# A change to a kernel

A Trainium2 kernel in raw Bass. Each change is traced through the code before it is run; then its result is given, and at the end why.

## The inputs

From the reference program:

~~~python
D_MODEL = 1024
BATCH = 1
SEQ = 256
DEPTH = 2
MLA_HEADS = 8
MLA_NOPE = 64
MLA_ROPE = 32
MLA_V = 64
MLA_QK = MLA_NOPE + MLA_ROPE
MLA_Q_RANK = 256
MLA_KV_RANK = 128
ROPE_THETA = 10000.0
Q_BLOCK = 128
MOBA_HEADS = 8
MOBA_HEAD_DIM = 64
MOBA_W = MOBA_HEADS * MOBA_HEAD_DIM
MOBA_BLOCK = 256
MOBA_TOPK = 3
MOBA_Q_CHUNK = 16
S5_GROUP = 16
S5_GROUPS = D_MODEL // S5_GROUP
S5_STATE = 64
S5_CHUNK = 128
DT_MIN = 1e-3
DT_MAX = 1e-1
D_FF = 4 * D_MODEL
EPS = 1e-6
N_EVEN = (DEPTH + 1) // 2
N_ODD = DEPTH // 2
IN_SIZES = [MLA_Q_RANK, MLA_KV_RANK, MLA_ROPE, MOBA_W, MOBA_W, MOBA_W]
IN_COLS = sum(IN_SIZES)
IN_SPLITS = [int(v) for v in np.cumsum(IN_SIZES)[:-1]]
MIX_WIDTH = MLA_HEADS * MLA_V + MOBA_W
DEPTH_2 = 1
D_MIX = D_MODEL
CONV_CH = D_MIX // 2
CONV_GROUPS = 8
CONV_K = 3
N_HEADS = 8
N_KV_HEADS = 2
HEAD_DIM = 64
ATTN_WIDTH = N_HEADS * HEAD_DIM
KV_WIDTH = N_KV_HEADS * HEAD_DIM
IN_WIDTH = 3 * CONV_CH + ATTN_WIDTH + 2 * KV_WIDTH
WINDOW = 128
BLOCK = 128
def setup_inputs(seed=0):
    out = dict(first_inputs(seed))
    for name, value in second_inputs(seed + 1).items():
        if name != "x":
            out[name + "_2"] = value
    return out
def setup_inputs(seed=0):
    import zlib
    import numpy as np
    out = dict(_drawn_inputs(seed))
    spreads = {}
    factors = {'mix_norm_g': 5.642,
     'g_cq': 8.0,
     'g_ckv': 8.0,
     'g_qn_mla': 8.0,
     'g_kn_mla': 8.0,
     'g_qn_moba': 8.0,
     'g_kn_moba': 8.0,
     'lam_re': 64.0,
     'lam_im': 30.368,
     'log_dt': 34.544,
     'b_re': 40.392,
     'b_im': 41.152,
     'c_re': 42.0,
     'c_im': 40.736,
     'b_ada_2': 3.953,
     'norm1_g_2': 2.674,
     'q_norm_g_2': 8.0,
     'k_norm_g_2': 8.0,
     'sinks_2': 200.0,
     'rel_bias_2': 11.591,
     'conv_out_g_2': 102.439,
     'attn_out_g_2': 100.492,
     'norm2_g_2': 30.16,
     'ffn_norm_g': 4.872,
     'peer_wq_2': 3.788,
     'peer_keys_2': 3.868,
     'peer_u_2': 4.853,
     'peer_v_2': 3.876}
    for name, (base, spread) in spreads.items():
        noise = np.random.default_rng([zlib.crc32(name.encode()), seed]).standard_normal(out[name].shape)
        drawn = base * np.exp(spread * noise) if base else spread * noise
        out[name] = jnp.asarray(drawn.astype(out[name].dtype))
    for name, factor in factors.items():
        out[name] = (out[name] * factor).astype(out[name].dtype)
    return out
~~~

## The kernel

This version passes the check below. Parts that the changes do not touch are left out, as marked.

~~~python
import math
from contextlib import ExitStack
import concourse.bass as bass
from concourse import mybir
import numpy as np
ALU = mybir.AluOpType
ACT = mybir.ActivationFunctionType
AX = mybir.AxisListType
F32 = mybir.dt.float32
F32R = mybir.dt.float32r
U32 = mybir.dt.uint32
I32 = mybir.dt.int32
# ... lines 13 to 45 left out
def pair_rows():
    at, out = 0, []
    for first, last, width in ((0, 1, 16), (1, 4, 8), (4, 8, 4), (8, 16, 1)):
        out.append((first, last, width, at))
        at += (last - first) * width
# ... lines 51 to 96 left out
def build_in(ctx, nc, T, out):
# ... lines 98 to 118 left out
    turned = signal("turned")
    mm_done = signal("matmul_done")
    u_done = signal("up_units_done")
    bank = [signal(f"bank{i}_empty", Bank) for i in range(8)]
    hi_cut = signal("weights_hi")
    ahi_cut = signal("act_hi_cut")
# ... lines 125 to 135 left out
    shifted = signal("shifted")
# ... lines 137 to 161 left out
        ap = ar[p0:p1, off:off + n]
        if len(dims) == 2:
            ap = ap.rearrange("p (a b) -> p a b", a=dims[0])
        elif len(dims) == 3:
            ap = ap.rearrange("p (a b c) -> p a b c", a=dims[0], b=dims[1])
        return ap
    def sm(name, p1=128):
        o, n = SML[name]
        return ar[0:p1, OFF_SM + o:OFF_SM + o + n]
    def B(ap, shape):
        return ap.to_broadcast(list(shape))
    def pb(i, *dims):
        n = 1
        for d in dims:
            n *= d
        ap = ps[i][:, 0:n]
        if len(dims) == 2:
            ap = ap.rearrange("p (a b) -> p a b", a=dims[0])
        elif len(dims) == 3:
            ap = ap.rearrange("p (a b c) -> p a b c", a=dims[0], b=dims[1])
        return ap
    places = {}
    def stat(name, n):
        if name not in places:
            places[name] = sum(m for _, m in places.values()), n
            assert sum(m for _, m in places.values()) <= NST - 32
        o = OFF_ST + places[name][0]
        return ar[:, o:o + n]
    plan = []
    for j, n in enumerate((512, 512, 512, 416)):
        plan += [(f"w_in{j}", T[f"w_in{j}"][u], 2 * n, 2) for u in range(4)]
    plan += [("w_o", T["w_o"][u], UNIT, 2) for u in range(8)]
    for layer in range(2):
        plan += [(f"ff1_{layer}", T["w_ff1"][layer, u], UNIT, 2) for u in range(32)]
        plan += [(f"ff2_{layer}", T["w_ff2"][layer, u], UNIT, 2) for u in range(32)]
        if layer == 0:
            plan += [("w_glu", T["w_glu"][u], UNIT, 2) for u in range(16)]
    plan += [("w_qkv", T["w_qkv0"][u], UNIT, 2) for u in range(4)]
    plan += [("w_qkv", T["w_qkv1"][u], 512, 2) for u in range(4)]
    plan += [("w_conv", T["w_conv"][u], UNIT, 2) for u in range(12)]
    plan += [("w_out", T["w_out"][u], UNIT, 2) for u in (0, 2, 3, 4, 6, 1, 7, 5)]
    plan += [("peer_wq", T["peer_wq"][u], UNIT, 2) for u in range(16)]
    plan += [("peer_u", T["peer_u"][u], UNIT, 0) for u in range(128)]
    plan += [("peer_v", T["peer_v"][u], UNIT, 2) for u in range(128)]
    chunks = [(i, c) for i, x in enumerate(plan) for c in range(x[3])]
    end = {}
    for n, (i, _) in enumerate(chunks):
        end[plan[i][0]] = n + 1
    last_cut = {i: n for n, (i, _) in enumerate(chunks)}
    len_of = {name: sum(plan[i][0] == name for i, _ in chunks) for name in end}
    first_u = next(i for i, x in enumerate(plan) if x[0] == "peer_u")
    def raw(i):
        o = OFF_RING + (i % NRAW) * UNIT
        return ar[:, o:o + plan[i][2]]
    def raw_in(i):
        return ring_in[i % NRAW], 16 * (i // NRAW + 1)
    def raw_piece(n):
        i, c = chunks[n]
        w = plan[i][2] // plan[i][3]
        return raw(i)[:, c * w:(c + 1) * w]
    def cut_places(n):
        i, _ = chunks[n]
        w = plan[i][2] // plan[i][3]
        o = (n % NHL) * CUT
        return wh[:, o:o + w], wl[:, o:o + w]
    POOL_LOWS = (2, 5)
    ident = sm("ident")
    xr = V(OFF_XR, 2, 1024)
    hn = V(OFF_HN, 2, 1024)
    HH = hth[:, :].rearrange("p (a b) -> p a b", a=8)
    HL = htl[:, :].rearrange("p (a b) -> p a b", a=8)
    HQ = [(hth[:, 512 * q:512 * (q + 1)].rearrange("p (m t) -> p m t", m=2),
           htl[:, 512 * q:512 * (q + 1)].rearrange("p (m t) -> p m t", m=2)) for q in range(4)]
    HQB = act_hl[:, :].rearrange("p (h q m t) -> p q m h t", h=2, q=4, m=2)
    got_small, got_rest = (small_in, 16), (rest_in, 16)
    got_rank = (rank_in, 32)
    got_ssm = (ssm_in, 64)
    got_win = (win_in, 32)
    X_BANK = {0: (4, 5, 6, 7), 1: (4, 5, 6, 7), 3: (2, 3, 6, 7)}
    def scale_at(s):
        return V(OFF_HN + 1536 if s == 2 else OFF_SCR, 2, 128)
    def turned_x(s, k):
        return pb(X_BANK[s][k // 2], 2, 2, 128)[:, k % 2]
    def x_gain(s):
        return sm("mixg")[:, 0:8] if s == 0 else sm("ffng")[:, 4 * (s - 1):4 * (s - 1) + 8]
    RANK = 28800
    PROJ, QM, KV, KF, OO = 0, 3904, 5440, 7488, 9024
    QT1, KT1, QT2, KT2, SC = 11072, 13120, 15168, 17216, 19264
    proj = V(PROJ, 2, 1952)
    in_w = (512, 512, 512, 416)
    in_bank = (0, 2, 6, 0)
    cT = V(SC, 3, 256)
    qm = V(QM, 2, 768)
    kv = V(KV, 2, 1024)
    q4 = qm.rearrange("p t (h d) -> p t h d", h=8)
    kf4 = V(KF, 2, 8, 96)
    kr4 = proj[:, :, 384:416].rearrange("p t (a d) -> p t a d", a=1)
    kv4 = kv.rearrange("p t (h d) -> p t h d", h=8)
    qt1, kt1, qt2, kt2 = V(QT1, 8, 256), V(KT1, 8, 256), V(QT2, 8, 256), V(KT2, 8, 256)
    ATT_ST = 24576
    ident_r, mask_r = HH[:, 7, 0:128], HL[:, 7, :].rearrange("p (a b) -> p a b", a=2)
    SQ_MOBA, SQ_K, SQ_Q = (SC + 3072, SC + 3584), SC + 3072, SC + 4608
    def moba_rows(which, t):
        return proj[:, t, 416 + 512 * which:928 + 512 * which]
    less_sinks = stat("less sinks", 8)
    def unit(K, hs, t, qt, kt, d, v, o, bias=None, sink=None, kv_head=None):
        ks = hs if kv_head is None else (kv_head, kv_head)
        return dict(K=K, q=[qt[0:d, h, t * 128:(t + 1) * 128] for h in hs], k=[kt[0:d, h, 0:K] for h in ks],
                    v=v, o=o, bias=bias, sink=sink, less_sink=less_sinks[:, hs[0]:hs[0] + 2])
    units0 = []
    for fam in range(2):
        qt, kt, d = ((qt1, kt1, 96), (qt2, kt2, 64))[fam]
        for hp in range(4):
            for t in range(2):
                hs = (2 * hp, 2 * hp + 1)
                if fam == 0:
                    vv = [[kv4[:, kb, h, 64:128] for kb in range(2)] for h in hs]
                else:
                    vv = [[proj[:, kb, 1440 + 64 * h:1504 + 64 * h] for kb in range(2)] for h in hs]
                units0.append(unit(128 * (t + 1), hs, t, qt, kt, d, vv, [x[:, 4 * fam + hp, t * 128:(t + 1) * 128] for x in (HH, HL)]))
    pj2 = V(4096, 2, 768)
    WB = 16384
    wb = V(WB, 8, 256)
    CV, YC = 0, 14336
    cvT = V(CV, 12, 256)
    yT = V(YC, 4, 256)
    KT3, QT3 = 6144, 7168
    qt3, kt3 = V(QT3, 8, 256), V(KT3, 2, 256)
    oT2 = V(9216, 4, 256)
    units1 = []
    for hp in range(4):
        for t in range(2):
            so = OFF_SM + SML["sinks"][0] + 2 * hp
            kh = hp // 2
            units1.append(unit(128 * (t + 1), (2 * hp, 2 * hp + 1), t, qt3, kt3, 64,
                               [[pj2[:, kb, 640 + 64 * kh:704 + 64 * kh] for kb in range(2)]] * 2,
                               oT2[:, hp, t * 128:(t + 1) * 128], wb[:, 2 * hp:2 * hp + 2, 128 * (1 - t):256],
                               ar[:, so:so + 2], kh))
# ... lines 300 to 306 stand in the diff
                if n >= first[c] and (made[c] < 4 or n >= last[c]):
                    next(gens[c], None)
                    made[c] += 1
            yield
    class Attention:
        def __init__(self, units):
            n = len(units)
            self.units, self.n = units, n
            self.DN = V(ATT_ST, n, 2)
            self.NM = V(ATT_ST + 2 * n, n, 2)
            self.SE = V(ATT_ST + 4 * n, n, 2)
        def bank(self, u):
            return (6, 0, 1)[u % 3] if self.units[u]["bias"] is None else u % 2
        def s(self, u):
            return V(ATT_ST + 128 + 512 * (u % 5), 2, self.units[u]["K"])
        def p(self, u):
            return V(ATT_ST + 2688 + 512 * (u % 3), self.units[u]["K"] // 64, 128)
    mla_moba, window_att = Attention(units0), Attention(units1)
    N_STAGES = 9
    N_DRAIN = 6
    def att_steps(att, *stages):
        for step in range(att.n + N_STAGES - 1):
            for k, f in sorted(stages, key=lambda x: -x[0]):
                if 0 <= step - k < att.n:
                    f(step - k)
            yield
    head_banks = {}
    def head_bank(*key):
        if key not in head_banks:
            n = len(head_banks)
            head_banks[key] = 7 if key[0] == "moba" else (2, 3, 4, 5)[n % 4]
        return head_banks[key]
    modT = V(OFF_ST + NST - 32, 4, 8)
    gate_cols = stat("gate columns", 16)
    gb = V(OFF_GB, 1, 1024)
    ADA_PARTS = (2, 5, 0, 1, 3, 4)
    N_ADA = 48
    cond_rows, cond_bent = V(12288, 1024), V(13312, 1024)
    gate_wide = V(13312, 8, 128)
    def ada_slot(n):
        return V(8192 + 1024 * (n % 4), 1024)
    def ada_column(n):
        part, k = ADA_PARTS[n // 8], n % 8
        if n < 16:
            return gate_cols[:, n:n + 1]
        return modT[:, (0, 1, None, 2, 3)[part], k:k + 1]
    def ada_due(step):
        return min(N_ADA, 50 * (step + 1) // 64)
    GATE_WIDE, GATE_SPREAD, GATE_ADDED = {12: 0}, {13: 0}, {15: 0}
    last_gate = gate_cols[:, 8:16]
    SIN, SOUT, SOWN, SROT = 8192, 16384, 24576, 28672
    M_in = V(SIN, 32, 2, 128)
    M_out = V(SOUT, 32, 2, 128)
    M_own = V(SOWN, 32, 128)
    Er, Ei = V(SROT, 32, 64), V(OFF_GB, 32, 64)
    b5, c5 = V(SROT, 2, 32, 16), V(SROT + 1024, 2, 32, 16)
    TA, TB, SK, ST5 = 30720, OFF_SCR, 31232, 31360
    g5 = V(SOWN + 2048, 32, 16)
    masked_b = V(OFF_HN, 32, 2, 32)
    powers = [[V(SOWN + 1024 * w + 512 * ri, 8, 4, 16) for ri in range(2)] for w in range(2)]
    wide_b = V(SOWN + 2048, 8, 2, 128)
    i32, d_rows, g_rows = V(SK, 32), V(SK + 32, 32), V(SK + 64, 32)
# ... lines 369 to 442 left out
    def spread_steps():
# ... lines 444 to 446 left out
        for j in range(N_EARLY // 2, 64):
            for n in range(4):
# ... lines 449 to 478 left out
                if j == 63 and n == 2:
                    yield "first",
# ... lines 481 to 499 left out
    def tensor_program(e):
# ... lines 501 to 510 left out
        def chunk(name):
            n = at["n"]
            at["n"] += 1
            assert plan[chunks[n][0]][0] == name
            e.wait_ge(hi_cut.sem, n + 1)
            e.wait_ge(lo_cut.sem, n + 1)
            return cut_places(n)
        def norm(s):
# ... lines 519 to 521 left out
            for t in range(2):
                e.wait_ge(*diagonal["norm", s, t])
                for n in range(4):
# ... lines 525 to 529 left out
                    if t == 1:
                        ins.then_inc(*turned("norm", s, n))
        def norm_ready(s):
            waited = set()
            def wait(k):
                if k not in waited:
                    waited.add(k)
                    e.wait_ge(*(alo_pool if k in POOL_LOWS else alo_cut)["norm", s, k])
            return wait
        def turn_x(s, half, ready):
            for t in range(2):
                ready(t)
                for k in range(4 * half, 4 * half + 4):
# ... lines 543 to 545 left out
                    if t == 1 and k % 2 == 1:
                        ins.then_inc(*turned("x", s, k // 2))
# ... lines 548 to 554 left out
        def first_pair(name, ready, *use, between=None):
            def piece(o, c, k0, opens=True, closes=True):
                h, l = [x.rearrange("p (k n) -> p k n", k=4) for x in c]
                for kk in range(4):
                    k = k0 + kk
                    ready(k)
                    ins = three(o, (h[:, kk, :], l[:, kk, :]), (HH[:, k, :], HL[:, k, :]), k == 0 and opens,
# ... lines 562 to 577 left out
        def lin_tok(name, n, banks, ready, *use, ks=range(8), order=range(8)):
            for k in ks:
# ... lines 580 to 584 left out
                for t in range(2):
                    at_t = slice(t * 128, (t + 1) * 128)
                    ins = three(pb(banks[t], n), (HH[:, k, at_t], HL[:, k, at_t]), (h, l), k == order[0], k == order[7])
                ins.then_inc(*w_used())
                yield
        def lin_tok_by_tiles(name, n, banks, ready, *use, order, between):
# ... lines 591 to 593 left out
            for t in range(2):
                at_t = slice(t * 128, (t + 1) * 128)
                for i, k in enumerate(order[4:]):
# ... lines 597 to 599 left out
                    ins = three(pb(banks[t], n), (HH[:, k, at_t], HL[:, k, at_t]), pieces[i], False, i == 3)
                    if t == 1:
                        ins.then_inc(*w_used())
                    elif i == 3:
                        ins.then_inc(*mm_done(name, "first tile"))
                    if i % 2 == 1:
                        yield
        def lin_T(name, bk, half, ready, *use, tokens=256, begun=0):
            for c in range(begun, 2):
# ... lines 609 to 611 left out
                for kk in range(4):
                    k = 4 * c + kk
                    ready(k)
                    ins = three(pb(bk, 2, tokens)[:, half, :], (h[:, kk, :], l[:, kk, :]),
                                (HH[:, k, 0:tokens], HL[:, k, 0:tokens]), k == 0, k == 7)
                ins.then_inc(*w_used())
                yield
        def rank_norms():
            for _ in range(5):
                yield
            for t in range(2):
# ... lines 623 to 626 left out
                ins.then_inc(*turned("ranks", t))
# ... lines 628 to 647 left out
        def heads_T(src, nh, d, rows, *key):
            for b in range((nh + 3) // 4):
# ... lines 650 to 656 left out
                ins.then_inc(*turned("heads", key, b))
# ... lines 658 to 674 left out
        def attention(name, att, ready):
            def scores(u):
# ... lines 677 to 679 left out
                for h in range(2):
                    ins = mm(pb(bk, 2, c["K"])[:, h, :], c["q"][h], c["k"][h], h == 0 or c["bias"] is not None,
                             c["bias"] is not None)
                if c["bias"] is None:
# ... lines 684 to 688 left out
            def turn(u):
# ... lines 690 to 696 left out
                ins.then_inc(*turned(name, u))
# ... lines 698 to 799 left out
        def s5_tables():
            for _ in range(17):
                yield
            for r in range(4):
                e.wait_ge(*tab_a["wide b", r])
                for k in range(4):
# ... lines 806 to 808 left out
                    ins.then_inc(*turned("s5 in", r, k))
# ... lines 810 to 917 left out
        def window():
# ... lines 919 to 927 left out
            def ready(u):
# ... lines 929 to 934 left out
                if u == 0:
                    e.wait_ge(*win_p["bias"])
# ... lines 937 to 971 left out
        def pick():
            for t in (1, 0):
# ... lines 974 to 981 left out
                ins.then_inc(*turned("picked", t))
# ... lines 983 to 1006 left out
        def rows_of_h():
            e.wait_ge(*bank[7]["norm", 5])
            for n in range(4):
                bk, first, half = row_bank[n], 192 + 32 * (n // 2), n % 2
                bank[bk].take(e, "rows", n)
                for k in range(4):
                    for sg in range(4):
                        ins = mm(pb(bk, 4, 128)[32 * sg:32 * sg + 32, k, :], hT5[:, 4 * half + k, first:first + 32],
# ... lines 1015 to 1032 left out
        def down_T(name):
            for j in range(63):
                hi, both_parts = HQ[j % 4][0], HQB[:, j % 4]
                for m in range(2):
                    first = j == 0 and m == 0
                    if (j, m) in ROW_SUMS:
                        row_sums(*ROW_SUMS[j, m])
                    for hf in range(2):
# ... lines 1041 to 1043 left out
                        for b in ((0, 2, 3, 1) if first else range(4)):
                            k, cols = 4 * hf + b, slice(128 * b, 128 * b + 128)
                            if first:
                                bank[k].take(e, name)
                            mm(pb(k, 2, ND), h[:, cols], both_parts[:, m, :, 0:ND], first, False)
# ... lines 1049 to 1108 left out
        first = lin_tok("w_o", 512, (0, 1), mixed0, "w_o", 0)
        for n, _ in enumerate(steps):
            if n >= mla_moba.n + N_STAGES - 1 - 8 - N_DRAIN:
                next(first)
        run(first)
# ... lines 1114 to 1150 left out
                if n % 2 == 0:
                    gen = u_unit(j, n // 2)
                next(gen)
            elif what == "spread":
                s, = a
                oa, ob = one_hots(s)
                bk = 2 + s % 4
                e.wait_ge(*ones_v["a_and_b", s])
                e.wait_ge(*ones_p["b", s])
                if one_hot_by(s, 3) == "scalar":
                    e.wait_ge(*bent["b", s])
                bank[bk].take(e, "spread", s)
                for k in range(4):
                    ins = mm(pb(bk, 4, 128)[:, k, :], oa[:, k, :], ob[:, k, :], True, True)
                ins.then_inc(*mm_done("spread", s))
        down_T("peer_v")
        back_to_tokens()
        assert at["n"] == len(chunks)
    def vector_program(e):
        at = dict(n=0, cut=0, last=end["peer_wq"] - 1)
        def tt(o, a, b, op):
            return e.tensor_tensor(o, a, b, op)
        def ts(o, a, s1, s2, op0, op1=None):
            return e.tensor_scalar(o, a, s1, s2, op0, op1) if op1 is not None else e.tensor_scalar(o, a, s1, None, op0)
        def stt(o, a, s, b, op0, op1):
            return e.scalar_tensor_tensor(out=o, in0=a, scalar=s, in1=b, op0=op0, op1=op1)
        def chunk():
            cut_ahead()
            at["n"] += 1
        def cut_ahead():
            while at["cut"] <= min(at["n"] + AHEAD, at["last"]):
                n = at["cut"]
                hi, lo = cut_places(n)
                e.wait_ge(hi_cut.sem, n + 1)
                tt(lo, raw_piece(n), hi.bitcast(F32), ALU.subtract).then_inc(*lo_cut())
                at["cut"] += 1
        def low(o, src, hi, *event):
            e.wait_ge(*ahi_cut[event])
            tt(o, src, hi.bitcast(F32), ALU.subtract).then_inc(*alo_cut(*event))
        def low_x(s, ks):
            for k in ks:
                if k % 2 == 0:
                    e.wait_ge(*ahi_cut["x", s, k // 2])
                stt(HL[:, k, :].rearrange("p (t n) -> p t n", t=2), turned_x(s, k), x_gain(s)[:, k:k + 1],
                    HH[:, k, :].rearrange("p (t n) -> p t n", t=2).bitcast(F32), ALU.mult,
                    ALU.subtract).then_inc(*alo_cut("x", s, k))
        def mean_square(s):
            ss = stat(f"norm{s}", 3)[:, 0:2]
            e.wait_ge(*squared["norm", s])
            ts(ss, ss, 1.0 / 1024, EPS, ALU.mult, ALU.add).then_inc(*stats("norm_var", s))
        def inverse(s):
            ss = stat(f"norm{s}", 5 if s > 3 else 3)[:, 0:2]
            e.reciprocal(ss, ss).then_inc(*stats("norm_rs", s))
        def norm_scale(s, t):
            ss = stat(f"norm{s}", 5)[:, t:t + 1]
            e.wait_ge(*rooted["norm", s, t])
            e.reciprocal(ss, ss).then_inc(*stats("norm_rs", s, t))
            e.wait_ge(*stats["norm_rs", s, t])
            ts(scale_at(s)[:, t, :], ident, ss, None, ALU.mult).then_inc(*diagonal("norm", s, t))
        def half_mean(s, tiles):
            ss = stat(f"norm{s}", 5)[:, 2 + tiles.start:2 + tiles.stop]
            e.wait_ge(*squared["norm", s, "half"])
            ts(ss, ss, 1.0 / 1024, EPS, ALU.mult, ALU.add).then_inc(*stats("norm half", s))
        def norm(s, gain, shift):
            hT = V(20480, 8, 256)
            chunk()
            for k in range(8):
                if k % 2 == 0:
                    e.wait_ge(*turned["norm", s, k // 2])
                    ts(hT[:, k, :].rearrange("p (t n) -> p t n", t=2), pb(4 + k // 2, 2, 2, 128)[:, 0],
                       gain[:, k:k + 1], shift[:, k:k + 1], ALU.mult, ALU.add).then_inc(*shifted("norm", s, k))
                if k > 0 and k - 1 not in POOL_LOWS:
                    low(HL[:, k - 1, :], hT[:, k - 1, :], HH[:, k - 1, :], "norm", s, k - 1)
                if k in (0, 2, 4, 5):
                    chunk()
            low(HL[:, 7, :], hT[:, 7, :], HH[:, 7, :], "norm", s, 7)
        def lin_tok(done=None, begun=0, cut=0):
            for k in range(begun, 8):
                if k >= cut:
                    chunk()
                if k == 7 and done is not None:
                    done()
                yield
        def lin_T(cut=0):
            for k in range(2):
                if k >= cut:
                    chunk()
                yield
        def rank_norms():
            s4 = stat("ranks", 4)
            yield
            e.wait_ge(*squared["ranks"])
            ts(s4[:, 0:2], s4[:, 0:2], 1.0 / 256, EPS, ALU.mult, ALU.add)
            ts(s4[:, 2:4], s4[:, 2:4], 1.0 / 128, EPS, ALU.mult, ALU.add).then_inc(*stats("ranks_var"))
            yield
            e.wait_ge(*rooted["ranks"])
            e.reciprocal(s4, s4).then_inc(*stats("ranks_rs"))
            e.wait_ge(*stats["ranks_rs"])
            for t in range(2):
                ts(proj[:, t, 0:256], proj[:, t, 0:256], s4[:, t:t + 1], None, ALU.mult)
                ins = ts(proj[:, t, 256:384], proj[:, t, 256:384], s4[:, 2 + t:3 + t], None, ALU.mult)
            ins.then_inc(*scaled("ranks"))
            for _ in range(4):
                yield
            gc = ar[:, OFF_SM + SML["gcq"][0]:OFF_SM + SML["gcq"][0] + 3]
            for t in range(2):
                e.wait_ge(*turned["ranks", t])
                tt(cT[:, :, t * 128:(t + 1) * 128], pb(4 + t, 4, 128)[:, 0:3, :], B(gc.unsqueeze(2), [128, 3, 128]),
                   ALU.mult).then_inc(bank[4 + t].sem, 1)
        cosv = sm("cos").rearrange("p (t a d) -> p t a d", t=2, a=1)
        sinv = sm("sin").rearrange("p (t a d) -> p t a d", t=2, a=1)
        rtmp = [V(SC + 2048 + 256 * m, 2, 8, 16) for m in range(4)]
        def rope_parts(src, nh):
            return src[:, :, :, 0:16], src[:, :, :, 16:32], [r[:, :, 0:nh, :] for r in rtmp]
        def rope_products(src, nh, name):
            c, s = B(cosv, [128, 2, nh, 16]), B(sinv, [128, 2, nh, 16])
            x1, x2, m = rope_parts(src, nh)
            if name == "q":
                e.wait_ge(*roped["k"])
            tt(m[0], x1, c, ALU.mult)
            tt(m[1], x2, s, ALU.mult)
            tt(m[2], x1, s, ALU.mult)
            tt(m[3], x2, c, ALU.mult).then_inc(*roped(name, "products"))
        def rope_sums(src, nh, name):
            x1, x2, m = rope_parts(src, nh)
            e.wait_ge(*roped[name, "products"])
            tt(x1, m[0], m[1], ALU.subtract)
            tt(x2, m[2], m[3], ALU.add).then_inc(*roped(name))
        def heads_sum(n, d, sq_at, event):
            r = stat(f"heads {event}", n)
            e.wait_ge(*squared["heads", event])
            e.tensor_reduce(r, V(sq_at, n, d), AX.X, ALU.add).then_inc(*stats("heads_sum", event))
            e.wait_ge(*stats["heads_sum", event])
            ts(r, r, 1.0 / d, EPS, ALU.mult, ALU.add).then_inc(*stats("heads_var", event))
        def heads_scale(src, n, d, event):
            r = stat(f"heads {event}", n)
            e.wait_ge(*rooted["heads", event])
            e.reciprocal(r, r).then_inc(*stats("heads_rs", event))
            e.wait_ge(*stats["heads_rs", event])
            tt(src, src, B(r.unsqueeze(2), [128, n, d]), ALU.mult).then_inc(*scaled("heads", event))
        def scale_heads(src, n, d, sq_at, event):
# ... lines 1292 to 1328 left out
        def attention(name, att):
            def mask(u):
# ... lines 1331 to 1334 left out
                if c["bias"] is None:
                    e.tensor_reduce(nm, sp, AX.X, ALU.max, negate=True).then_inc(*masked(name, u))
                else:
                    if u >= 5:
                        e.wait_ge(*turned[name, u - 5])
                    if u == 0:
                        e.wait_ge(*gains["sinks"])
                    for h in range(2):
                        ins = e.tensor_tensor_reduce(sv[:, h, :], sp[:, h, :], c["bias"][:, h, :], -1.0,
# ... lines 1344 to 1359 left out
            def probs(u):
                bk = 2 + u % 2
                if u % 2 == 0 and name == "mixer0":
                    e.wait_ge(*turned[name, u])
# ... lines 1364 to 1366 left out
            def low_result(u):
                if name == "mixer0":
                    hi, lo = att.units[u]["o"]
                    e.wait_ge(*ahi_cut["mixed0", u])
# ... lines 1371 to 1425 left out
        def ada_end():
# ... lines 1427 to 1429 left out
            tt(last_gate, last_gate, sm("bgate"), ALU.add).then_inc(*ada_v("last gate"))
        def cut_pair(name, j, src):
            hi, lo = [x[:, :, 0:src.shape[2]] for x in HQ[j % 4]]
            low(lo, src, hi, name, j)
# ... lines 1434 to 1487 left out
        def s5_tables():
# ... lines 1489 to 1514 left out
            for ri in range(2):
                tt(b5[:, ri], b5[:, ri], g5, ALU.mult).then_inc(*tab_v("gain", ri))
                yield
            e.wait_ge(*tab_v["gain", 1])
# ... lines 1519 to 1573 left out
        def gelu_low(b):
            c = slice(2 * b, 2 * b + 2)
            e.wait_ge(*ahi_cut["glu", b])
            tt(HL[:, c, :], pb(6 + b % 2, 2, 256), HH[:, c, :].bitcast(F32),
               ALU.subtract).then_inc(bank[6 + b % 2].sem, 1)
        def s5():
# ... lines 1580 to 1594 left out
            def scan(b):
# ... lines 1596 to 1598 left out
                if b == 0:
                    e.wait_ge(*tab_p["first"])
# ... lines 1601 to 1626 left out
        def glu():
            first = end["w_glu"] - 32
# ... lines 1629 to 1651 left out
            assert first + 32 == at["n"]
# ... lines 1653 to 1672 left out
        def window():
            def heads(first, n):
                return pj2[:, :, first:first + 64 * n].rearrange("p t (a b) -> p t a b", a=n)
            def scale(n, event):
# ... lines 1677 to 1690 left out
            scale(2, "window k")
            yield
            scale(8, "window q")
# ... lines 1694 to 1696 left out
        def group_rms(c, src, gain, at_row):
# ... lines 1698 to 1706 left out
            for m in range(2):
                ins = stt(src[:, m, :], src[:, m, :], gain[:, m:m + 1], spread_r[:, m, :], ALU.mult, ALU.mult)
            ins.then_inc(bank[bk].sem, 1)
            yield
            low(HL[:, c:c + 2, :], src, HH[:, c:c + 2, :], "mixed1", c)
# ... lines 1712 to 1726 left out
        def pick(t):
# ... lines 1728 to 1738 left out
            for first, last, n, o in PAIR_ROWS:
                m = last - first
                ins = tt(CAND[:, :, o:o + m * n].rearrange("p h (a b) -> p h a b", a=m),
                         B(va[:, :, 0, first:last].unsqueeze(3), [128, 8, m, n]),
# ... lines 1743 to 1805 left out
            e.wait_ge(*turned["picked", t])
# ... lines 1807 to 1887 left out
        for ks, last in (((0,), 0), ((1,), 1), ((2, 3), 2), ((4, 5), 3)):
            low_x(0, ks)
            at["last"] = last
            cut_ahead()
        at["last"] = end["peer_wq"] - 1
# ... lines 1893 to 1944 left out
        for t in range(2):
            if t == 0:
                e.wait_ge(*mm_done["w_out", "first tile"])
# ... lines 1948 to 1981 left out
        for what, *a in spread_steps():
# ... lines 1983 to 1986 left out
            elif what == "cut":
                at["last"] = end["peer_wq"] + 1
                cut_ahead()
            elif what == "first":
# ... lines 1991 to 1995 left out
        at["last"] = len(chunks) - 1
# ... lines 1997 to 2005 left out
                e.wait_ge(*mm_done["out", t, hf])
                tt(xs, pb(b, 512), xs, ALU.add).then_inc(*x_added("peer", t, hf))
    def scalar_program(e):
        at = dict(n=0, cut=0, last=end["peer_wq"] - 1)
        def act(o, a, f, **k):
            return e.activation(o, a, f, **k)
        def copy(o, a):
            return e.activation(o, a, ACT.Copy)
        def chunk():
            cut_ahead()
            at["n"] += 1
        def cut_ahead():
            while at["cut"] <= min(at["n"] + AHEAD, at["last"]):
                n = at["cut"]
                i, c = chunks[n]
                if c == 0:
                    e.wait_ge(*raw_in(i))
                if n >= NHL:
                    e.wait_ge(w_used.sem, n - NHL + 1)
                copy(cut_places(n)[0], raw_piece(n)).then_inc(*hi_cut())
                at["cut"] += 1
        def cut_x(s, ks):
            for k in ks:
                if k % 2 == 0:
                    e.wait_ge(*turned["x", s, k // 2])
                ins = act(HH[:, k, :].rearrange("p (t n) -> p t n", t=2), turned_x(s, k), ACT.Copy,
                          scale=x_gain(s)[:, k:k + 1])
                if k % 2 == 1:
                    ins.then_inc(*ahi_cut("x", s, k // 2))
        def square(s, t, place):
            return act(place, xr[:, t, :], ACT.Square, accum_out=stat(f"norm{s}", 3)[:, t:t + 1])
        def squares(s, ready, places):
            for t in range(2):
                ready(t)
                ins = square(s, t, places[t])
            ins.then_inc(*squared("norm", s))
        def root(s, t):
            st = stat(f"norm{s}", 5)
            e.wait_ge(*squared["norm", s, t])
            e.wait_ge(*stats["eps" if s < 5 and t == 0 else "norm half", s])
            act(st[:, t:t + 1], st[:, t:t + 1], ACT.Sqrt, bias=st[:, 2 + t:3 + t],
                scale=1.0 / 1024).then_inc(*rooted("norm", s, t))
        def rows_roots(s, scratch, name):
            st = stat(f"norm{s}", 5)
            act(st[:, 4:5], sm("ones")[:, 0:1], ACT.Sqrt)
            e.wait_ge(*bank[2][name])
            e.wait_ge(*bank[3][name])
            act(V(scratch, 1024), xr[:, 0, :], ACT.Square, accum_out=st[:, 0:1]).then_inc(*squared("norm", s, 0))
            root(s, 0)
            e.wait_ge(*bank[4][name])
            act(V(scratch + 1024, 512), xr[:, 1, 0:512], ACT.Square,
                accum_out=st[:, 3:4]).then_inc(*squared("norm", s, "half"))
            e.wait_ge(*bank[5][name])
            act(V(scratch, 512), xr[:, 1, 512:1024], ACT.Square, accum_out=st[:, 1:2]).then_inc(*squared("norm", s, 1))
            root(s, 1)
        def half_squares(s, half, t, at):
            return act(V(20480 + 512 * (2 * half + t), 512), xr[:, t, 512 * half:512 * half + 512], ACT.Square,
                       accum_out=stat(f"norm{s}", 5)[:, at + t:at + t + 1])
        def norm(s, gain, shift):
            hT = V(20480, 8, 256)
            for _ in range(4):
                chunk()
# ... lines 2068 to 2075 stand in the diff
                else:
                    e.wait_ge(*bank[4 + k // 2]["norm", s])
                    copy(HH[:, k, :], hT[:, k, :]).then_inc(*ahi_cut("norm", s, k))
                if k == 4:
                    chunk()
        def lin_tok(done=None, begun=0, cut=0):
            for k in range(begun, 8):
                if k >= cut:
                    chunk()
                if k == 7 and done is not None:
                    done()
                yield
        def lin_T(cut=0):
            for k in range(2):
                if k >= cut:
                    chunk()
                yield
        def in_block(j, cut=0):
            n = in_w[j]
            def done():
                e.wait_ge(w_used.sem, end[f"w_in{j}"])
                if j == 3:
                    copy(ident_r, ident).then_inc(*copied("mask"))
                if j == 0:
                    e.wait_ge(*stats["norm_rs", 0])
                for t in range(2):
                    act(proj[:, t, 512 * j:512 * j + n], pb(in_bank[j] + t, n), ACT.Copy,
                        scale=stat("norm0", 3)[:, t:t + 1]).then_inc(bank[in_bank[j] + t].sem, 1)
            return lin_tok(done, cut=cut)
        def rank_norms():
            s4 = stat("ranks", 4)
            e.wait_ge(*bank[1]["in", 0])
            act(V(SC + 768, 256), proj[:, 0, 0:256], ACT.Square, accum_out=s4[:, 0:1])
            act(V(SC + 1024, 128), proj[:, 0, 256:384], ACT.Square, accum_out=s4[:, 2:3]).then_inc(*squared("ranks", 0))
            e.wait_ge(*squared["ranks", 0])
            act(V(SC + 768, 256), proj[:, 1, 0:256], ACT.Square, accum_out=s4[:, 1:2])
            act(V(SC + 1024, 128), proj[:, 1, 256:384], ACT.Square, accum_out=s4[:, 3:4]).then_inc(*squared("ranks"))
            yield
            e.wait_ge(*stats["ranks_var"])
            act(s4, s4, ACT.Sqrt).then_inc(*rooted("ranks"))
            yield
            yield
            yield
        def rank_rows():
            for hf in range(2):
                e.wait_ge(*mm_done["ukv", hf])
                for t in range(2):
                    bk = 6 * t + hf
                    copy(kv[:, t, hf * 512:(hf + 1) * 512], pb(bk, 512)).then_inc(bank[bk].sem, 1)
            s5_angles()
            chunk()
            for t in range(2):
                heads_root(8, ("moba", 0, t))
            e.wait_ge(*mm_done["uq"])
            for t in range(2):
                for hf in range(2):
                    bk = 2 + 2 * t + hf
                    copy(qm[:, t, hf * 384:(hf + 1) * 384], pb(bk, 384)).then_inc(bank[bk].sem, 1)
        def heads_square(src, n, d, sq_at, event):
            act(V(sq_at, n, d), src, ACT.Square).then_inc(*squared("heads", event))
        def heads_root(n, event):
            r = stat(f"heads {event}", n)
# ... lines 2138 to 2141 left out
        def scale_heads(src, n, d, sq_at, event, before=None):
# ... lines 2143 to 2150 left out
        def heads_T(nh, d, t, dst, gain, scaled_gain, *key):
            for b in range((nh + 3) // 4):
                bk = head_bank(*key, b)
                m = min(4, nh - 4 * b)
                e.wait_ge(*turned["heads", key, b])
                if scaled_gain is not None:
                    e.wait_ge(*gains[scaled_gain])
                act(dst[0:d, 4 * b:4 * b + m, t * 128:(t + 1) * 128],
                    ps[bk][0:d, 0:m * 128].rearrange("p (a b) -> p a b", a=m), ACT.Copy,
                    scale=gain).then_inc(bank[bk].sem, 1)
                yield
        def prepare():
            e.wait_ge(*roped["k"])
            e.wait_ge(*bank[7]["ukv"])
            for t in range(2):
                copy(kf4[:, t, :, 64:96], B(kr4[:, t, :, :], [128, 8, 32]))
                ins = copy(kf4[:, t, :, 0:64], kv4[:, t, :, 0:64])
# ... lines 2168 to 2197 left out
        def attention(name, att):
            def exps(u):
                c, sv, nm, bk = att.units[u], att.s(u), att.NM[:, u, :], att.bank(u)
                e.wait_ge(*masked[name, u])
                if c["bias"] is None and u >= 5:
                    e.wait_ge(*turned[name, u - 5])
                src = pb(bk, 2, c["K"]) if c["bias"] is None else sv
                for h in range(2):
                    ins = act(sv[:, h, :], src[:, h, :], ACT.Exp, bias=nm[:, h:h + 1],
                              scale=1.0 if c["bias"] is None else -1.0, accum_out=att.DN[:, u, h:h + 1])
# ... lines 2208 to 2211 left out
            def probs(u):
                bk = 2 + u % 2
                if u % 2 == 1 or name != "mixer0":
                    e.wait_ge(*turned[name, u])
                    if u >= 3:
                        e.wait_ge(*mm_done[name, "values", u - 3])
                    copy(att.p(u), pb(bk, att.units[u]["K"] // 64, 128)).then_inc(bank[bk].sem, 1)
            def result(u):
                bk = 4 + u % 2
                e.wait_ge(*mm_done[name, "values", u])
                if name == "mixer0":
                    copy(att.units[u]["o"][0], ps[bk][:, 0:128]).then_inc(*ahi_cut("mixed0", u))
                else:
                    copy(att.units[u]["o"], ps[bk][:, 0:128]).then_inc(bank[bk].sem, 1)
# ... lines 2226 to 2245 left out
        def cut_pair(name, j, src, ready):
# ... lines 2247 to 2249 left out
            copy(HQ[j % 4][0][:, :, 0:src.shape[2]], src).then_inc(*ahi_cut(name, j))
# ... lines 2251 to 2304 left out
        def s5_tables():
# ... lines 2306 to 2308 left out
            for ri in range(2):
                e.wait_ge(*tab_v["gain", ri])
                for g in range(2):
                    ins = act(masked_b[:, :, ri, 16 * g:16 * g + 16], b5[:, ri], ACT.Copy, scale=mask(g))
# ... lines 2313 to 2315 left out
            def spread(w, r, ri, g):
# ... lines 2317 to 2319 left out
                return act(dst, powers[w][ri], ACT.Copy, scale=mask(g, -1 if w == 0 and ri else 1))
            def m_in(r, k):
                e.wait_ge(*turned["s5 in", r, k])
                copy(M_in[:, 8 * r + 2 * k:8 * r + 2 * k + 2, :, :].rearrange("p q a b -> p (q a b)"),
# ... lines 2324 to 2326 left out
            for r in range(4):
# ... lines 2328 to 2342 left out
                if r > 0:
                    e.wait_ge(*turned["s5 in", r - 1, 3])
# ... lines 2345 to 2363 left out
            for k in range(2):
                bk = 6 + k
                e.wait_ge(*mm_done["s5 own", k])
                for q in range(4):
                    for jj in range(4):
                        ins = copy(M_own[32 * jj:32 * jj + 32, 16 * k + 4 * q:16 * k + 4 * q + 4, 32 * jj:128],
# ... lines 2370 to 2378 left out
        def s5_decay(b):
# ... lines 2380 to 2382 left out
            copy(decay[b % 2][:, :, 1:64],
                 B(trow(R4)[:, 8 * b:8 * b + 8].unsqueeze(2), [128, 8, 63])).then_inc(*tab_a("decay", b))
        def s5():
            def chunks_u(b):
                bk = 6 + b % 2
                e.wait_ge(*mm_done["s5_u", b])
                copy(chunk_u[:, 8 * b:8 * b + 8, :], pb(bk, 8, 64)).then_inc(bank[bk].sem, 1)
# ... lines 2390 to 2405 left out
        def gelu_high(b):
            e.wait_ge(*mm_done["s5_turned", b])
            copy(HH[:, 2 * b:2 * b + 2, :], pb(6 + b % 2, 2, 256)).then_inc(*ahi_cut("glu", b))
# ... lines 2409 to 2428 left out
        def qkv(j, n, begun=0):
            def done():
                e.wait_ge(w_used.sem, end["w_qkv"] - 8 * (1 - j))
                for t in range(2):
                    copy(pj2[:, t, 512 * j:512 * j + n], pb(2 * j + t, n)).then_inc(bank[2 * j + t].sem, 1)
            return lin_tok(done, begun)
        def conv():
            for j in range(6):
# ... lines 2437 to 2440 left out
                copy(cvT[:, 2 * j:2 * j + 2, :], pb(bk, 2, 256)).then_inc(bank[bk].sem, 1)
# ... lines 2442 to 2461 left out
        def group_rms(c, src, at_row, ready):
# ... lines 2463 to 2468 left out
            act(r, pb(bk, 8), ACT.Sqrt, bias=sm("eps")).then_inc(bank[bk].sem, 1)
# ... lines 2470 to 2474 left out
            copy(HH[:, c:c + 2, :], src).then_inc(*ahi_cut("mixed1", c))
        def pick():
            R3 = RIA[2].rearrange("p (h k) -> p h k", h=8)
            for t in (1, 0):
                for n in range(PICK_EXP[t]):
                    if t == 1 and n == PICK_ROWS - 2:
                        copy(part_h.rearrange("p k (a b) -> p k a b", a=8),
# ... lines 2482 to 2489 left out
        def scores(b):
            for t in (1, 0):
                bk = score_bank(t, b)
                e.wait_ge(*mm_done["key_scores", t, b])
                copy(scs[:, t, 4 * b:4 * b + 4, :], pb(bk, 4, 128)).then_inc(bank[bk].sem, 1)
        def one_hot(s):
# ... lines 2496 to 2498 left out
            for k in range(2, 4):
# ... lines 2500 to 2503 left out
                act(ob[:, k, :], iota, ACT.Abs, bias=nib[:, s, k - 2:k - 1]).then_inc(*bent("distance", s, k))
                e.wait_ge(*bent["distance", s, k])
                n = 4 * s + k
                ins = act(ob[:, k, :], ob[:, k, :], ACT.Relu, bias=gT[:, n:n + 1], scale=ng[:, s, k - 2:k - 1])
                if k == 3:
                    ins.then_inc(*bent("b", s))
        def copy_rest(waiting):
            for s, cols in waiting:
                if cols < 128:
# ... lines 2513 to 2515 left out
                    copy(X[:, cols:128, 4 * s:4 * s + 4], gv[:, cols:128, :]).then_inc(bank[bk].sem, 1)
# ... lines 2517 to 2532 left out
        def rows_of_h():
            e.wait_ge(*pick_v[("axis", 1, 14), 4, 1])
            for n in range(6):
                e.wait_ge(*mm_done["rows", n])
                half = slice(512 * (n % 2), 512 * (n % 2) + 512)
                copy(row_h[n // 2][:, half], pb(row_bank[n], 512)).then_inc(bank[row_bank[n]].sem, 1)
# ... lines 2539 to 2544 left out
        for k, last in ((0, 1), (2, 2), (4, 3)):
            cut_x(0, (k, k + 1))
            at["last"] = last
            cut_ahead()
        at["last"] = end["peer_wq"] - 1
# ... lines 2550 to 2614 left out
        for j in range(8):
# ... lines 2616 to 2619 left out
            copy(qp[:, 2 * j:2 * j + 2, :], pb(j % 2, 2, 256)).then_inc(bank[j % 2].sem, 1)
# ... lines 2621 to 2629 left out
        e.wait_ge(*turned["picked", 0])
        for h in range(2):
            ins = copy(hU[:, 4 * h:4 * h + 4, :], hT5[:, 4 * h:4 * h + 4, 0:ND])
# ... lines 2633 to 2640 left out
        for what, *a in spread_steps():
# ... lines 2642 to 2645 left out
            elif what == "cut":
                at["last"] = end["peer_wq"] + 1
                cut_ahead()
            elif what == "first":
# ... lines 2650 to 2658 left out
        at["last"] = len(chunks) - 1
        down("peer_v", 128, lambda j: X[:, 2 * j:2 * j + 2, :], ready)
        for k in range(8):
            e.wait_ge(*mm_done["down bank", k])
            act(row_out[:, k, 0:ND], pb(k, 2, ND)[:, 1, :], ACT.Copy,
                scale=last_gate[:, k:k + 1])
            act(row_out[:, k, ND:256], ps[k][:, 2 * ND:2 * ND + N_ROWS], ACT.Copy,
                scale=last_gate[:, k:k + 1]).then_inc(*copied("row_out", k))
# ... lines 2667 to 2672 left out
    def gpsimd_program(e):
# ... lines 2674 to 2676 left out
        def lows(s):
            hT = V(20480, 8, 256)
            for k in POOL_LOWS:
                e.wait_ge(*ahi_cut["norm", s, k])
                tt(HL[:, k, :], hT[:, k, :], HH[:, k, :].bitcast(F32), ALU.subtract).then_inc(*alo_pool("norm", s, k))
        def ts(o, a, s1, s2, op0, op1=None):
            return e.tensor_scalar(o, a, s1, s2, op0, op1) if op1 is not None else e.tensor_scalar(o, a, s1, None, op0)
# ... lines 2684 to 2783 left out
        e.wait_ge(*ahi_cut["mixed0", 15])
# ... lines 2785 to 2789 left out
        e.wait_ge(*turned["s5 in", 3, 3])
# ... lines 2791 to 2796 left out
        ins.then_inc(*tab_p("first"))
# ... lines 2798 to 2806 left out
        ins.then_inc(*win_p("bias"))
        e.wait_ge(*win_p["bias"])
# ... lines 2809 to 2896 left out
def _arrays(a):
# ... lines 2898 to 2911 left out
    sml["starts"] = np.broadcast_to(np.array([o + n * i for first, last, n, o in PAIR_ROWS for i in range(last - first)], f), (128, 16))
# ... lines 2913 to 2994 left out
~~~

## The check

Each version is built for the chip and then run in the instruction-level simulator with its race detector on. The run must end, and the outputs must be finite and agree with the reference within bounds. A version can fail by a data race, a semaphore race, a deadlock, NaN or inf, wrong values, a read of memory that it has not written, or a refusal by the build. The simulator fills memory that was never written with NaN and refuses most reads of bytes that still belong to an earlier tile.

## Change 1, to the kernel above

~~~diff
--- before.py
+++ after.py
@@ -300,7 +300,7 @@
     MIX_ORDER = (0, 1, 4, 5, 6, 7, 2, 3)
     GROUP_BANK = {0: 1, 2: 1, 4: 0, 6: 0}
     def groups(gens):
-        first, last = {4: 23, 0: 24, 6: 28, 2: 33}, {4: 29, 0: 28, 6: 32, 2: 37}
+        first, last = {0: 24, 4: 23, 6: 28, 2: 33}, {4: 29, 0: 28, 6: 32, 2: 37}
         made = {c: 0 for c in first}
         for n in range(40):
             for c in first:
@@ -2068,8 +2068,10 @@
             e.wait_ge(*gains[f"norm{s - 3}"])
             for k in range(8):
                 if k % 2 == 0:
+                    e.wait_ge(*turned["norm", s, k // 2])
+                    act(HH[:, k, :].rearrange("p (t n) -> p t n", t=2), pb(4 + k // 2, 2, 2, 128)[:, 0],
+                        ACT.Identity, bias=shift[:, k:k + 1], scale=gain[:, k:k + 1]).then_inc(*ahi_cut("norm", s, k))
                     e.wait_ge(*shifted["norm", s, k])
-                    copy(HH[:, k, :], hT[:, k, :]).then_inc(*ahi_cut("norm", s, k))
                     act(hT[:, k + 1, :].rearrange("p (t n) -> p t n", t=2), pb(4 + k // 2, 2, 2, 128)[:, 1],
                         ACT.Identity, bias=shift[:, k + 1:k + 2],
                         scale=gain[:, k + 1:k + 2]).then_inc(bank[4 + k // 2].sem, 1)
~~~

### Trace

1. Hunk 1 alters the insertion order of `first` in `groups` from 4, 0, 6, 2 to 0, 4, 6, 2, with the same numbers. It touches the order of group steps, hence banks 0 and 1 through `GROUP_BANK`. Hunk 2 alters the Scalar `norm` for even k. `HH[:, k, :]` is now made by `act(..., ACT.Identity, bias=shift, scale=gain)` from half 0 of bank 4+k//2 after `turned`. Its `ahi_cut` increment moves to that instruction, the wait on `shifted` now follows it, and the `copy` from `hT` is gone.

2. Hunk 1 by hand: `for c in first:` fixes the order at one n.
 - n=23: only group 4.
 - n=24: group 0 step 1, then group 4 step 2; before, the reverse.
 - n=27: group 0 makes its fourth step, and group 4 has 4 made and stands until 29.
 - n=28: group 0 goes on, group 6 starts.
 - n=33: group 2 starts.

 Could two groups swap uses of one bank? Groups 0 and 2 use bank 1, groups 4 and 6 use bank 0, so the swapped pair never shares a bank. The order among 0 and 2, and among 4 and 6, stays. `made` is keyed by c, so the step counts are unchanged. The callers of `groups` and parts of `group_rms` are left out. The printed lines show no fault here.

3. Hunk 2, operands. ScalarE may read PSUM and write SBUF. `gain[:, k:k + 1]` and `shift[:, k:k + 1]` are per-partition operands, and `e.wait_ge(*gains[f"norm{s - 3}"])` stands before the loop. The shape is 128 by 2 by 128 on both sides, as in the Vector `ts`. The count of `ahi_cut` increments is still one per k, in the same k order.

4. Hunk 2, values. Vector makes `hT = x*gain + shift`; Scalar makes the high part from the same formula, perhaps one rounding apart. The low part is `hT - HH`, so high plus low still restores `hT` if both are complete. No value fault follows from the rounding.

5. Hunk 2, overwriting `HH`. Could the earlier write hit a matmul still reading old `HH`? The Scalar waits on `turned["norm", s, k // 2]`, incremented by a TensorE instruction queued after the earlier matmuls. By the Trainium skill's TensorE page, matmuls complete in program order. Those readers are finished.

6. What did the removed order carry? Before: Vector writes `hT[:, k]` and increments `shifted`; Scalar waits on `shifted`, copies, increments `ahi_cut`. A waiter on `ahi_cut["norm", s, k]` thus also knew `hT[:, k]` was complete. Now the increment needs only `turned`.
 - k=0: `ahi_cut(0)` may land before Vector's `ts` into `hT[:, 0]` completes.
 - k=2: Scalar has waited on `shifted(0)`, not yet on `shifted(2)`, when `ahi_cut(2)` is issued.
 - k=6: likewise, only `shifted(4)` is behind it.

7. Who reads `hT` on that event? GpSimd `lows`, with `POOL_LOWS = (2, 5)`: `e.wait_ge(*ahi_cut["norm", s, k])`, then `tt(HL[:, k, :], hT[:, k, :], HH[:, k, :].bitcast(F32), ALU.subtract)`. For k=2 the bytes `hT[:, 2, :]` are written by Vector's `ts(...).then_inc(*shifted("norm", s, k))`. GpSimd waits on no `shifted`. Its printed chain is `turned(1)` on TensorE, then Scalar's Identity, then `ahi_cut(2)`; the Vector write of k=2 is in none of them. So a cross-engine read after write is left unordered. For k=5 the Scalar itself writes `hT[:, 5]`, waits on `bank[6]` and then copies, so that one stays ordered.

8. Vector's own lows. At k=1, `low(HL[:, 0, :], hT[:, 0, :], ...)` waits on `ahi_cut(0)` and reads what the same engine wrote. Does queue order suffice? The Trainium skill's VectorE page says the DRAIN does not make a same-engine read after write safe without a semaphore. The `chunk()` after k=0 may put instructions between, but no completion wait on `shifted(0)` is among the printed ones. This is a second lost order, and k=6 read at iteration 7 is the same.

9. PSUM. Scalar's new read of bank 4+k//2 and Vector's `ts` from `pb(4 + k // 2, 2, 2, 128)[:, 0]` both start on `turned["norm", s, k // 2]`. For k=0 that is bank 4, all quadrants, by two engines with nothing between them. The PSUM page counts two reads of one bank and quadrant by different engines as a collision. Before, Scalar touched the bank only after `shifted`. This is a third unordered pair, of the bank-conflict kind.

10. Hang: Scalar's new wait on `turned` comes from TensorE, which needs nothing from this iteration, and `shifted` is still raised by Vector independently. No cycle appears.

11. Weighing: hunk 1 looks harmless. Hunk 2 loses the edge from Vector's `hT` write to GpSimd's read at k=2, leaves Vector's own reads unguarded, and lets two engines into one bank. The race exists on every schedule as a missing order, ahead of any wrong values. The forecast is a data race.

Verdict before the run: it fails with a data race (chance of passing: 4 in 100).

### Result

The version failed with a data race.

~~~text
PsumBankConflict: PSUM bank conflict (core 0): Activation READ(ps4) and the earlier DVE READ(ps4) both use PSUM bank 4, partitions 0-31, and nothing orders them: the earlier instruction is DVE instruction #794 and engine Activation is only synchronized with DVE instructions through #792.
Prior Instruction I-6991 : DVE TensorScalarPtr wait:S[turned]>=63 out=[dt.float32@arena_set+20480:[[44863, 128], [1, 256]]] in=[dt.float32@ps4_set:[[512, 128], [1, 256]], dt.float32@arena_set+44254:[[44863, 128], [1, 1]], dt.float32@arena_set+44319:[[44863, 128], [1, 1]]] op0=AluOpType.mult reverse0=False op1=AluOpType.add reverse1=False apply_transpose=False is_tensor_scalar_addr=False is_scalar_tensor_tensor=False is_tensor_tensor_scan=False negate_second_output=False  update:S[shifted]++1
Current Instruction I-2581 : ACT Activation wait:S[turned]>=63 out=[dt.float32r@act_hi_lo_set:[[4096, 128], [1, 256]]] in=[dt.float32@ps4_set:[[512, 128], [1, 256]], dt.float32@arena_set+44319:[[44863, 128], [1, 1]], dt.float32@arena_set+44254:[[44863, 128], [1, 1]], 0] func=ActivationFunctionType.Identity  update:S[act_hi_cut]++1
~~~

## Trying a fix

Step 9 found this fault: DVE instruction #794 is Vector's `ts` on bank 4 at k=0, ended by `shifted`; Activation is synchronized only through #792. Waiting on `shifted` before the new `act` also restores the orders that steps 7 and 8 name.

~~~diff
--- before.py
+++ after.py
@@ -2069,8 +2069,7 @@
             for k in range(8):
                 if k % 2 == 0:
-                    e.wait_ge(*turned["norm", s, k // 2])
+                    e.wait_ge(*shifted["norm", s, k])
                     act(HH[:, k, :].rearrange("p (t n) -> p t n", t=2), pb(4 + k // 2, 2, 2, 128)[:, 0],
                         ACT.Identity, bias=shift[:, k:k + 1], scale=gain[:, k:k + 1]).then_inc(*ahi_cut("norm", s, k))
-                    e.wait_ge(*shifted["norm", s, k])
                     act(hT[:, k + 1, :].rearrange("p (t n) -> p t n", t=2), pb(4 + k // 2, 2, 2, 128)[:, 1],
                         ACT.Identity, bias=shift[:, k + 1:k + 2],
~~~

`shifted` follows both `turned` and Vector's read of the bank, so each Scalar read of banks 4 to 7 comes after Vector's. `ahi_cut` then implies a complete `hT` again, for Vector and GpSimd. The counts stay the same, and no wait cycle arises, since Vector raises `shifted` before it waits on that `ahi_cut`. The low part absorbs a rounding difference. What remains is the reordering in `groups`, whose step bodies are partly left out; a second fault there is unlikely. Chance of passing: 90 in 100.

The patched version passed the check.

The run confirms that `shifted` ahead of the new `act` clears the conflict (not run on a chip). This cures the fault: Scalar's read of the bank now waits until Vector's read of it is complete. By the code, `ahi_cut` for an even k also follows Vector's `hT` write again. The direct read of PSUM stays; the overlap of Scalar's and Vector's reads of half 0 is given up. The step bodies behind the hunk in `groups` are partly left out.

## Why change 1 failed

The deciding rule comes from the message and from the Trainium skill's PSUM page: two engines may not use one bank and quadrant together, reads included. Before the change, `e.wait_ge(*shifted["norm", s, k])` stood ahead of Scalar's first read of the bank. That page measured ScalarE read against VectorE read raising `PSUM_COLLISION` with wrong data, so a chip is at risk whenever the reads overlap (this kernel on a chip: not run).

The trace in hindsight. The forecast of a data race was right, and step 9 decided it. Steps 7 and 8 describe edges that the printed code does lose, but the message reports neither, and neither was run alone. Step 8 could have added k=4, which Vector reads at iteration 5 in the same way. The patched version carries all these edges again through `shifted`, with `POOL_LOWS` unchanged. Steps 2 and 5 lean partly on left-out lines, the callers of `groups` and the earlier matmuls.

To carry over. When an engine's input is moved from an SBUF copy back to the PSUM bank it came from, check that a wait still orders the new read and the other engine's read of the same bank and quadrant, one way or the other, even if both only read. Check too who relied on the moved increment to know that the SBUF copy was complete.
